# A change to a kernel

A Trainium2 kernel in raw Bass. Each change is traced through the code before it is run; then its result is given, and at the end why.

## The inputs

From the reference program:

~~~python
D_MODEL = 1024
BATCH = 1
SEQ = 512
DEPTH = 1
HEAD_DIM = 64
ATTN_GROUPS = ((128, 1), (512, 4), (2048, 16))
HEADS_PER_GROUP = 4
N_ATTN_HEADS = HEADS_PER_GROUP * len(ATTN_GROUPS)
ATTN_WIDTH = N_ATTN_HEADS * HEAD_DIM
ATTN_OUT_WIDTH = HEADS_PER_GROUP * HEAD_DIM
CONV_WIDTH = D_MODEL
CONV_K = 3
N_BUCKETS = 32
MAX_DISTANCE = 2048
N_EXPERTS = 32
TOP_K = 4
D_EXPERT = D_MODEL
SWIGLU_LIMIT = 7.0
SWIGLU_ALPHA = 1.702
MOE_BLOCK = 128
EPS = 1e-6
IN_SPLITS = (CONV_WIDTH, CONV_WIDTH, CONV_WIDTH, ATTN_WIDTH, ATTN_WIDTH, ATTN_WIDTH, D_MODEL, D_MODEL)
IN_WIDTH = sum(IN_SPLITS)
IN_CUTS = tuple(int(c) for c in np.cumsum(IN_SPLITS)[:-1])
kernel_name = "hybrid_gated_conv_dilated_attn_moe"
_drawn_inputs = setup_inputs
def setup_inputs(seed: int = 0) -> dict:
    key = jax.random.key(seed)
    ks = jax.random.split(key, 20)
    f32 = jnp.float32
    nrm = lambda k, shape, scale: jax.random.normal(k, shape, f32) * scale
    return {
        "x": nrm(ks[0], (BATCH, SEQ, D_MODEL), 1.0),
        "norm1_g": 1.0 + nrm(ks[1], (DEPTH, D_MODEL), 0.01),
        "w_in": nrm(ks[2], (DEPTH, D_MODEL, IN_WIDTH), D_MODEL ** -0.5),
        "q_norm_g": 1.0 + nrm(ks[3], (DEPTH, HEAD_DIM), 0.01),
        "k_norm_g": 1.0 + nrm(ks[4], (DEPTH, HEAD_DIM), 0.01),
        "rel_bias": nrm(ks[5], (N_BUCKETS, N_ATTN_HEADS), 0.1),
        "conv_w": nrm(ks[6], (DEPTH, CONV_K, CONV_WIDTH), CONV_K ** -0.5),
        "w_branch_conv": nrm(ks[7], (DEPTH, CONV_WIDTH, D_MODEL), CONV_WIDTH ** -0.5),
        "w_branch_attn": nrm(ks[8], (DEPTH, ATTN_OUT_WIDTH, D_MODEL), ATTN_OUT_WIDTH ** -0.5),
        "w_out": nrm(ks[9], (DEPTH, D_MODEL, D_MODEL), D_MODEL ** -0.5),
        "norm2_g": 1.0 + nrm(ks[10], (DEPTH, D_MODEL), 0.01),
        "w_router": nrm(ks[11], (DEPTH, D_MODEL, N_EXPERTS), D_MODEL ** -0.5),
        "b_router": nrm(ks[12], (DEPTH, N_EXPERTS), 0.01),
        "w_gate_up": nrm(ks[13], (DEPTH, N_EXPERTS, D_MODEL, 2 * D_EXPERT), D_MODEL ** -0.5),
        "b_gate_up": nrm(ks[14], (DEPTH, N_EXPERTS, 2 * D_EXPERT), 0.01),
        "w_down": nrm(ks[15], (DEPTH, N_EXPERTS, D_EXPERT, D_MODEL), D_EXPERT ** -0.5),
        "b_down": nrm(ks[16], (DEPTH, N_EXPERTS, D_MODEL), 0.01),
    }
def setup_inputs(seed=0):
    import zlib
    import numpy as np
    out = dict(_drawn_inputs(seed))
    spreads = {}
    factors = {'q_norm_g': 6.342, 'k_norm_g': 8.0, 'rel_bias': 2.986, 'b_gate_up': 8.0, 'b_down': 8.0}
    for name, (base, spread) in spreads.items():
        noise = np.random.default_rng([zlib.crc32(name.encode()), seed]).standard_normal(out[name].shape)
        drawn = base * np.exp(spread * noise) if base else spread * noise
        out[name] = __import__('jax').numpy.asarray(drawn.astype(out[name].dtype))
    for name, factor in factors.items():
        out[name] = (out[name] * factor).astype(out[name].dtype)
    return out
~~~

## The kernel

This version passes the check below. Parts that the changes do not touch are left out, as marked.

~~~python
import math
from contextlib import ExitStack
import numpy as np
import concourse.bass as bass
from concourse import mybir
F32 = mybir.dt.float32
F32R = mybir.dt.float32r
BF16 = mybir.dt.bfloat16
U32 = mybir.dt.uint32
ALU = mybir.AluOpType
ACT = mybir.ActivationFunctionType
AX = mybir.AxisListType
P = 128
D = 1024
S = 512
NB = S // P
KD = D // P
DH = 64
HPG = 4
NG = 3
NH = HPG * NG
QT = NH * DH // P
AW = NH * DH
NE = 32
TOPK = 4
LIMIT = 7.0
ALPHA = 1.702
EPS = 1e-6
BUCKETS = 32
WINDOWS = ((128, 1), (512, 4), (2048, 16))
MAXDIST = 2048
NEG = -1e30
NSH = 2 * NB - 1
VEC = 2 * P
MAXOVER = S * TOPK // (P + 1)
MAXBLK = NE + MAXOVER
NCOL = MAXBLK + 1
OUT_OF_RANGE = 1 << 14
RAW = 3
UN = 4
XRAW, XUN = 6, 8
CH = 2048
UH = CH // 2
AHEAD = 3
C_ID, C_TRI, C_BLK, C_ONE, C_IOTA = 0, 128, 256, 384, 512
C_TOK, C_RMOD, C_SPARE, C_REC = 640, 644, 645, 646
NREC = NB * TOPK
C_END = C_REC + NREC
FILL = 16
# ... lines 50 to 64 left out
def bucket(dist):
    exact = BUCKETS // 2
    d = np.maximum(dist.astype(np.float32), np.float32(1.0))
    large = exact + (np.log(d / np.float32(exact)) / np.float32(math.log(MAXDIST / exact))
                     * np.float32(BUCKETS - exact)).astype(np.int32)
    return np.where(dist < exact, dist, np.minimum(large, BUCKETS - 1))
def bucket_rows():
    n = np.arange(VEC) - (P - 1)
    rows = np.zeros((BUCKETS + 1, NSH + 2, VEC), np.float32)
    for v in range(NSH + 2):
        g = max(0, v - NSH + 1)
        window, dil = WINDOWS[g]
        dist = -NB * n + (NB - 1 - v if g == 0 else 0)
        ok = (dist >= 0) & (dist <= window) & (dist % dil == 0)
        rows[bucket(np.maximum(dist, 0)), v, np.arange(VEC)] = ok
        rows[BUCKETS, v] = np.where(ok, 0.0, NEG)
    return rows.reshape(BUCKETS + 1, -1)
def weight_chunks():
    order = [("q", i) for i in range(3)] + [("k", i) for i in range(3)] + [("v", i) for i in range(3)]
    for i in range(4):
        order += [("cc", i), ("cx", i), ("cb", i)]
    order += [("gc", 0), ("wba", 0), ("wbc", 0)]
    for i in range(1, 4):
        order += [("gc", i), ("wbc", i)]
    order += [("ga", i) for i in range(4)]
    order += [("wo", i) for i in range(4)]
    return order
CHUNKS = weight_chunks()
NF = len(CHUNKS)
UF = 2 * NF
CPE = 12
UPE = 2 * CPE
PAIRS = HPG // 2 * NB
IN_COL = {"cb": 0, "cc": D, "cx": 2 * D, "q": 3 * D, "k": 3 * D + AW, "v": 3 * D + 2 * AW,
# ... lines 99 to 101 left out
    def units(n):
        nonlocal unit
        for _ in range(n):
            steps.append(("unit", unit))
            unit += 1
# ... lines 107 to 121 left out
STEPS = front_steps()
# ... lines 123 to 142 left out
EVENTS = tile_events()
EV = {(kind, i): n for n, (kind, i, _, _) in enumerate(EVENTS)}
FREED = []
for _kind, _i, _bank, _eng in EVENTS:
    FREED.append((_eng, 1 + sum(e == _eng for e, _ in FREED)))
DONE = {}
# ... lines 149 to 151 left out
BEFORE = []
for _n, _e in enumerate(EVENTS):
    BEFORE.append(max((m for m in range(_n) if EVENTS[m][2] == _e[2]), default=None))
def hybrid_block(nc, x, norm1_g, w_in, q_norm_g, k_norm_g, rel_bias, conv_w, w_branch_conv,
# ... lines 156 to 158 left out
    with ctx:
        def sb(name, shape, dt=F32):
            return ctx.enter_context(nc.sbuf_tensor(name, shape, dt))
        def sem(name):
            return ctx.enter_context(nc.semaphore(name))
        vec_dram = nc.dram_tensor("toeplitz_vectors", (NH, (NSH + 2) * VEC), F32, kind="Internal").ap()
        h2_dram = nc.dram_tensor("expert_inputs", (S, D), F32, kind="Internal").ap()
        slot_dram = nc.dram_tensor("slot_records", (P * NCOL, 2), U32, kind="Internal").ap()
        ps = ctx.enter_context(nc.psum_tensor("ps", [P, 8, 512], F32))
        cst = sb("cst", [P, C_END])
# ... lines 169 to 174 left out
        ublk = sb("ublk", [P, NCOL + 2], U32)
# ... lines 176 to 184 left out
        work = sb("work", [P, 4 * D])
        with nc.sbuf_tensor("hT", [P, 2, KD, S], F32R) as hT:
# ... lines 187 to 198 left out
        gT = r1[:, 3 * D:3 * D + P]
        qk = r2[:, :].rearrange("p (j s) -> p j s", j=2 * QT)
        ya = r2[:, 0:4 * D].rearrange("p (k s) -> p k s", k=KD)
        x2 = r2[:, 0:4 * D].rearrange("p (b d) -> p b d", b=NB)
# ... lines 203 to 220 left out
        eb = tail[:, 1840:1840 + NCOL]
        off32 = tail[:, 1888:1920]
# ... lines 223 to 238 left out
        relm = work[0:BUCKETS + 1, 3584:3584 + NH]
        stage = work[0:34 + KD, 3600:3728]
        h2T = work[:, :].rearrange("p (k s) -> p k s", k=KD)
        act = work[:, 0:1024].rearrange("p (m n) -> p m n", m=2)
        g1b, u1b, sgb = work[:, 1024:1536], work[:, 1536:2048], work[:, 2048:2560]
        hot = work[:, 2560:3584].rearrange("p (e b n) -> p e b n", e=2, b=NB)
        byexp = work[:, 0:512].rearrange("p (b k e) -> p b k e", b=NB, k=TOPK)
        byoff = work[:, 512:1024].rearrange("p (b k e) -> p b k e", b=NB, k=TOPK)
        ov1 = work[:, 3072:3072 + MAXOVER * NE].rearrange("p (j e) -> p j e", e=NE)
        ov2 = work[:, 3584:3584 + MAXOVER * NE].rearrange("p (j e) -> p j e", e=NE)
        xTh, xTl = xT[:, 0:KD], xT[:, KD:2 * KD]
        aT = oT[:, :, :, :].rearrange("p a b (c n) -> p (a b c) n", n=P)
        aTh, aTl = aT[:, 0:KD], aT[:, KD:2 * KD]
        bk_A, bk_B, bk_D, bk_T = 0, 2, 4, 6
        x_in = [sem(f"x_in{b}") for b in range(NB)]
        c_in = sem("c_in")
        st_in = sem("st_in")
        bk_in = sem("bk_in")
        vec_out = sem("vec_out")
# ... lines 258 to 293 left out
        blocks_ok, offsets_pe, tables_ok, over_ok = [sem(n) for n in ("blocks_ok", "offsets_pe", "tables_ok", "over_ok")]
        down_bias_in, gates_ok, gT_pe, gT_ok, down_bias_pe, x2_biased = [
            sem(n) for n in ("down_bias_in", "gates_ok", "gT_pe", "gT_ok", "down_bias_pe", "x2_biased")]
# ... lines 297 to 307 left out
        act_ok = sem("act_ok")
        y_ok = sem("y_ok")
        y_out = sem("y_out")
        slots_set, slots_out, slots_in = sem("slots_set"), sem("slots_out"), sem("slots_in")
        places_ok, records_ok = sem("places_ok"), sem("records_ok")
        row_column_ok = sem("row_column_ok")
        out_set = sem("out_set")
        rows_free = sem("rows_free")
        BEGIN, ACT0, ACT1, ROWS0, ROWS1 = range(5)
        FIRST_ROWS = 3
        def tile(g, which):
            return 4 * g + (1 + which)
        def hi_tile(g, which):
            return 4 * g + which
        def unit_base(g):
            return UF if isinstance(g, int) and g == 0 else UPE * g + (UF - 8)
# ... lines 324 to 328 left out
        out_v = out[0:S].rearrange("(i b) d -> i b d", b=NB)
        h2_v = h2_dram.rearrange("(i b) d -> i b d", b=NB)
        def front_source(c):
            name, i = CHUNKS[c]
            cols = slice(256 * i, 256 * i + 256)
            if name == "wba":
                return w_ba_v
            if name == "wbc":
                return w_bc_v[:, :, cols]
            if name == "wo":
                return w_out_v[:, :, cols]
            return w_in_v[:, :, IN_COL[name] + 256 * i:IN_COL[name] + 256 * i + 256]
        def raw_unit(n, slot):
            half = raw[:, slot, UH * (n % 2):UH * (n % 2) + UH]
            if n < UF and CHUNKS[n // 2][0] == "wba":
                return raw[:, slot, :].rearrange("p (k n) -> p k n", k=2)[:, :, 512 * (n % 2):512 * (n % 2) + 512]
            return half
        def expert_raw(g, c):
            q = c if isinstance(g, int) and g == 0 else c - 4
            slot = (q + RAW) % XRAW
            nth = (CPE // XRAW) * g + (q // XRAW + 1)
            return (raw[:, slot, :] if slot < RAW else more_raw[:, slot - RAW, :]), slot, nth
        def expert_unit(i, j):
            slot = j % XUN
            if slot < UN:
                return (w_hi, w_lo)[i][:, slot, :]
            return zT[:, i, 2 * (slot - UN):2 * (slot - UN) + 2, :].rearrange("p k s -> p (k s)")
        def expert_pair(i, c):
            slot = 2 * c % XUN
            if slot < UN:
                return (w_hi, w_lo)[i][:, slot:slot + 2, :].rearrange("p u h -> p (u h)")
            return zT[:, i, 2 * (slot - UN):2 * (slot - UN) + 4, :].rearrange("p k s -> p (k s)")
        def packed(t, n):
            if n < UF and CHUNKS[n // 2][0] == "wba":
                return t[:, n % UN, :].rearrange("p (k n) -> p k n", k=2)
            return t[:, n % UN, :]
        def toeplitz(head, g):
            v0 = 0 if g == 0 else NSH + g - 1
            nv = NSH if g == 0 else 1
            base = vec_dram[head:head + 1, VEC * v0:VEC * v0 + 1]
            return bass.AP(base.tensor, base.offset, [[1, P], [VEC, nv], [1, P]])
        block = ctx.enter_context(nc.Block())
        @block.sync
        def _(sp):
            sp.dma_start(bk_sb, buckets).then_inc(bk_in, 16)
            sp.dma_start(relm[0:BUCKETS, :], rel_bias).then_inc(bk_in, 16)
            sp.dma_start(cst[:, :], consts).then_inc(c_in, 16)
            for b in range(NB):
                sp.dma_start(xin[:, b, :], x_v[:, b, :]).then_inc(x_in[b], 16)
            sp.wait_ge(records_ok, 1)
            sp.dma_start(slot_dram.rearrange("(p c) i -> p c i", p=P), slots[:, 2:NCOL + 2, :]).then_inc(slots_set, 16)
            sp.dma_start(stage[0:8, :], norm1_g[0].rearrange("(k p) -> k p", p=P)).then_inc(st_in, 16)
            sp.dma_start(stage[34:34 + KD, :], norm2_g[0].rearrange("(k p) -> k p", p=P)).then_inc(st_in, 16)
# ... lines 382 to 385 left out
            def load_front(c):
                if c >= RAW:
                    sp.wait_ge(split_lo, 2 * (c - RAW) + 2)
                dst = raw[:, c % RAW, :].rearrange("p (k n) -> p k n", k=2 if CHUNKS[c][0] == "wba" else KD)
                sp.dma_start(dst, front_source(c)).then_inc(rawin[c % RAW], 16)
# ... lines 391 to 399 left out
            for c in range(RAW, NF):
# ... lines 401 to 405 left out
                if CHUNKS[c] == ("wo", 3):
                    sp.wait_ge(merged_ok, KD)
                    for b in range(NB):
                        sp.dma_start(x2[:, b, :], x_v[:, b, :]).then_inc(x2_in, 16)
                    sp.dma_start(g2b, bass.AP(
                        norm2_g.tensor, norm2_g.offset, [[0, P], [1, D]])).then_inc(g2_in, 16)
                    sp.dma_start(wr_sb, w_router[0].rearrange("(k p) e -> p k e", p=P)).then_inc(wr_in, 16)
                    sp.dma_start(br_sb, bass.AP(b_router.tensor, b_router.offset, [[0, P], [1, NE]])).then_inc(wr_in, 16)
            def load_expert(g, c, e, first=False, what=None):
                dst, slot, _ = expert_raw(g, c)
                if not first:
# ... lines 417 to 460 left out
        def _(pe):
            def bank_free(ev):
                before = BEFORE[ev]
                if before is not None:
                    eng, n = FREED[before]
                    pe.wait_ge(freed[eng], n)
            def three(dst, a_hi, a_lo, b_hi, b_lo, start, stop):
                pe.matmul(dst, a_hi, b_hi, start=start, stop=False)
                pe.matmul(dst, a_hi, b_lo, start=False, stop=False)
                return pe.matmul(dst, a_lo, b_hi, start=False, stop=stop)
# ... lines 471 to 535 left out
            def square_sums(j):
                ev = EV[("ss", j)]
                bank_free(ev)
                pe.wait_ge(squares_ok, j + 1)
                pe.matmul(ps[:, EVENTS[ev][2], :], cst[:, C_BLK:C_BLK + P], yv[:, j % 2, :],
                          start=True, stop=True).then_inc(done, 1)
# ... lines 542 to 560 left out
            def turn(n):
                pe.wait_ge(probs_ok, 2 * n + 2)
                for c in range(6):
                    for e in range(2):
                        dst = ps[:, 4 + e, P * c:P * c + P] if c < 4 else ps[:, 6 + e, P * (c - 4):P * (c - 3)]
                        last = pe.transpose(dst, prob[:, e, P * c:P * c + P], ident)
                last.then_inc(probsT_pe, 1)
            def values(n):
                pair, b = divmod(n, NB)
                pe.wait_ge(probsT_a, n + 1)
                pe.wait_ge(probsT_d, n + 1)
                for c in range(6):
                    for e in range(2):
                        head = HPG * (0 if c < 4 else c - 3) + 2 * pair + e
                        src = pT[:, e, P * c:P * c + P] if c < 4 else pT23[:, e, P * (c - 4):P * (c - 3)]
                        last = pe.matmul(ps[DH * e:DH * e + DH, 7, 256:256 + P],
                                         v_sb[:, c if c < 4 else b, DH * head:DH * head + DH], src,
                                         start=(c == 0), stop=(c == 5))
                last.then_inc(values_pe, 1)
# ... lines 580 to 632 left out
            def turn_rows(half):
                for k in range(4):
                    last = pe.transpose(ps[:, bk_T + half, P * k:P * k + P],
                                        xs[:, 4 * half + k::KD], ident)
                last.then_inc(turned_pe, 1)
            def turn_act(half):
                for k in range(4):
                    last = pe.transpose(ps[:, bk_T + half, P * k:P * k + P], act[:, half, k::4], ident)
                last.then_inc(turned_pe, 1)
# ... lines 642 to 647 left out
            def gate_up(g, j):
                half, k = divmod(j, 8)
                base = bk_A + 2 * half
                wh, wl = expert_unit(0, j), expert_unit(1, j)
                pe.wait_ge(split_lo, unit_base(g) + (j + 1))
                if k == 0:
                    for s in range(2):
                        pe.matmul(ps[:, base + s, :], sel[:, bass.ds(g, 1), :],
                                  bpart[:, D * s + 512 * half:D * s + 512 * half + 512],
                                  start=True, stop=False)
                for s in range(2):
                    c = slice(512 * s, 512 * s + 512)
                    last = three(ps[:, base + s, :], xTh[:, k, :], xTl[:, k, :], wh[:, c], wl[:, c],
                                 False, k == KD - 1)
                last.then_inc(used, 1)
            def down(g, pos, k):
                wh, wl = expert_unit(0, pos), expert_unit(1, pos)
                pe.wait_ge(split_lo, unit_base(g) + (pos + 1))
                for s in range(2):
                    c = slice(512 * s, 512 * s + 512)
                    last = three(ps[:, bk_D + s, :], aTh[:, k, :], aTl[:, k, :], wh[:, c], wl[:, c],
                                 k == 0, k == KD - 1)
                last.then_inc(used, 1)
            def next_rows(g, half):
                if half == 0:
                    pe.wait_ge(xs_in, 16 * g + 32)
                    pe.wait_ge(turned_read, FIRST_ROWS if isinstance(g, int) and g == 0 else tile(g, ACT1))
                turn_rows(half)
            pe.wait_ge(turned_read, FIRST_ROWS)
            def down_bias(n):
                for b in range(NB):
                    last = pe.matmul(ps[:, bk_D + b, :], gT[NE * b:NE * b + NE, :],
                                     bdn[NE * b:NE * b + NE, 512 * n:512 * n + 512], start=True, stop=True)
                last.then_inc(down_bias_pe, 1)
            for j in range(16):
                gate_up(0, j)
                if j == 3:
                    pe.wait_ge(gates_ok, 1)
                    pe.transpose(ps[:, bk_D, 0:P], gmat.rearrange("p b e -> p (b e)"), ident).then_inc(gT_pe, 1)
                if j == 7:
                    pe.wait_ge(gT_ok, 1)
                    pe.wait_ge(down_bias_in, 16 * NB)
                    down_bias(0)
                if j == 11:
                    pe.wait_ge(x2_biased, 1)
                    down_bias(1)
            pe.wait_ge(x2_biased, 2)
            next_rows(0, 0)
            next_rows(0, 1)
            with pe.Fori(1, nblk) as g:
                pe.wait_ge(turned_read, tile(g, BEGIN))
                for j in range(16):
                    if j == 8:
                        pe.wait_ge(act_ok, 2 * g + 1)
                    gate_up(g, j)
                    if j == 1:
                        pe.wait_ge(act_ok, 2 * g)
                        turn_act(0)
                    if j == 3:
                        pe.wait_ge(act_ok, 2 * g + 1)
                        turn_act(1)
                pe.wait_ge(y_ok, 2 * g)
# ... lines 710 to 716 left out
            pe.wait_ge(turned_read, tile(nblk, BEGIN))
            pe.wait_ge(act_ok, 2 * nblk)
            turn_act(0)
            pe.wait_ge(act_ok, 2 * nblk + 1)
            turn_act(1)
            pe.wait_ge(y_ok, 2 * nblk)
# ... lines 723 to 726 left out
        def _(sc):
            def split(n):
                sc.wait_ge(rawin[(n // 2) % RAW], 16 * (n // 2 // RAW + 1))
                if n >= UN:
                    sc.wait_ge(used, n - UN + 1)
                nc.scalar.activation(packed(w_hi, n), raw_unit(n, (n // 2) % RAW), ACT.Copy).then_inc(split_hi, 1)
# ... lines 733 to 753 left out
            for kind, n in STEPS:
# ... lines 755 to 838 left out
                elif kind == "PV":
                    pair, b = divmod(n, NB)
                    sc.wait_ge(values_pe, n + 1)
                    nc.scalar.activation(oT[:, 0, pair, P * b:P * b + P][:, ::-1], ps[:, 7, 256:256 + P],
                                         ACT.Copy).then_inc(oT_hi, 1)
            def split_expert(g, c):
                chunk, slot, nth = expert_raw(g, c)
                sc.wait_ge(xraw_in[slot], 16 * nth)
                sc.wait_ge(used, unit_base(g) + (2 * c - XUN + 2))
                nc.scalar.activation(expert_pair(0, c), chunk, ACT.Copy).then_inc(split_hi, 2)
# ... lines 849 to 870 left out
            nblk = sc.value_load(ublk[0:1, NCOL:NCOL + 1], min_val=NE, max_val=MAXBLK)
            def turned(g, which, dst, bank):
                sc.wait_ge(turned_pe, tile(g, which))
                nc.scalar.activation(dst, ps[:, bank, :].rearrange("p (k n) -> p k n", n=P),
                                     ACT.Copy).then_inc(turned_hi, 1)
            def sigmoid(g, half):
                sc.wait_ge(used, unit_base(g) + (8 * half + 8))
                nc.scalar.activation(g1b, ps[:, bk_A + 2 * half, :], ACT.Relu, scale=-1.0,
                                     bias=stat[:, 24:25]).then_inc(gate_clamped, 1)
                sc.wait_ge(gate_clamped, 2 * g + half + 1)
                sc.wait_ge(act_ok, 2 * g + half + 1)
                nc.scalar.activation(sgb, g1b, ACT.Sigmoid, scale=-ALPHA,
                                     bias=stat[:, 25:26]).then_inc(sigmoid_ok, 1)
            def store_y(g, units, stored):
                sc.wait_ge(used, units)
                sc.wait_ge(rows_free, stored)
                sc.wait_ge(row_column_ok, stored)
                for s in range(2):
                    nc.scalar.activation(ysb[:, 512 * s:512 * s + 512], ps[:, bk_D + s, :],
                                         ACT.Copy, scale=uix[:, 2:3].bitcast(F32)).then_inc(y_ok, 1)
            for c in range(XUN // 2, 8):
                split_expert(0, c)
                if c == 6:
                    sigmoid(0, 0)
            split_expert(1, 0)
            split_expert(1, 1)
            turned(0, ROWS0, xTh[:, 0:4, :], bk_T)
            turned(0, ROWS1, xTh[:, 4:8, :], bk_T + 1)
            sigmoid(0, 1)
            with sc.Fori(1, nblk) as g:
                store_y(g, unit_base(g), g)
                for c in range(2, CPE):
                    split_expert(g, c)
                    if c == 2:
                        turned(g, ACT0, aTh[:, 0:4, :], bk_T)
                    if c == 3:
                        turned(g, ACT1, aTh[:, 4:8, :], bk_T + 1)
                    if c == 6:
                        sigmoid(g, 0)
                    if c == 10:
# ... lines 911 to 922 left out
        def _(ve):
            links = [0]
            def link(ins):
                links[0] += 1
                ins.then_inc(chain, 1)
                ve.wait_ge(chain, links[0])
            def split(n):
                ve.wait_ge(split_hi, n + 1)
                nc.vector.tensor_tensor(packed(w_lo, n), raw_unit(n, (n // 2) % RAW), packed(w_hi, n).bitcast(F32),
                                        ALU.subtract).then_inc(split_lo, 1)
            nc.vector.memset(stat[:, 24:25], LIMIT)
            nc.vector.memset(stat[:, 25:26], ALPHA * LIMIT)
# ... lines 935 to 939 left out
            nc.vector.tensor_copy(slots[:, :, 0], cst[:, C_SPARE:C_SPARE + 1].to_broadcast([P, NCOL + 2])
                                  ).then_inc(records_ok, 1)
            nc.vector.tensor_copy(rec[:, :, 0], cst[:, C_REC:C_END]).then_inc(records_ok, 1)
            ve.wait_ge(pe_small, 1)
            link(nc.vector.tensor_copy(small[:, :], ps[:, 7, 0:34 + KD]))
            nc.vector.tensor_scalar(small[:, 32:33], small[:, 32:33], DH ** -0.5, None, ALU.mult).then_inc(small_rd, 1)
            ve.wait_ge(rstd_s, 1)
            link(nc.vector.reciprocal(stat[:, 4:8], stat[:, 4:8]))
            for b in range(NB):
                nc.vector.tensor_scalar(xin[:, b, :], xin[:, b, :], stat[:, 4 + b:5 + b], None,
                                        ALU.mult).then_inc(xn_ok, 1)
            for n in range(AHEAD):
                split(n)
            ve.wait_ge(small_rd, 1)
            for k in range(KD):
                ve.wait_ge(hi_ok, k + 1)
                nc.vector.scalar_tensor_tensor(hT[:, 1, k, :], ps[:, k, :], small[:, k:k + 1],
                                               hT[:, 0, k, :].bitcast(F32), ALU.mult,
                                               ALU.subtract).then_inc(freed["dve"], 1)
            def convolve(m, t):
                u, y = cu[:, m, :], yv[:, m, :]
                tap = [small[:, 8 + KD * i + t:9 + KD * i + t] for i in range(3)]
                link(nc.vector.tensor_scalar(y, u, tap[2], None, ALU.mult))
                def add(dst, src, w):
                    link(nc.vector.scalar_tensor_tensor(dst, src, w, dst, ALU.mult, ALU.add))
                add(y[:, P:S], u[:, 0:S - P], tap[1])
                add(y[:, 1:P], u[:, S - P:S - 1], tap[1])
                add(y[:, 2 * P:S], u[:, 0:S - 2 * P], tap[0])
                y2, u2 = [a.rearrange("p (b n) -> p b n", b=NB) for a in (y, u)]
                nc.vector.scalar_tensor_tensor(y2[:, 0:2, 1:P], u2[:, 2:4, 0:P - 1], tap[0], y2[:, 0:2, 1:P],
                                               ALU.mult, ALU.add).then_inc(conv_ok, 1)
            for kind, n in STEPS:
                if kind == "unit":
# ... lines 973 to 993 left out
                    for m in range(2):
                        t = 2 * i + m
                        if name == "cx":
# ... lines 997 to 999 left out
                            nc.vector.tensor_tensor(cu[:, m, :], cu[:, m, :], ps[:, EVENTS[ev][2], :],
                                                    ALU.mult).then_inc(freed["dve"], 1)
                        if name == "cx" and m == 1:
                            ve.wait_ge(freed["dve"], FREED[ev][1])
# ... lines 1004 to 1006 left out
                        if name == "cb":
# ... lines 1008 to 1010 left out
                            nc.vector.tensor_tensor(yv[:, m, :], yv[:, m, :], ps[:, EVENTS[ev][2], :],
                                                    ALU.mult).then_inc(freed["dve"], 1)
                            ve.wait_ge(z_hi, t + 1)
                            nc.vector.tensor_tensor(zT[:, 1, t, :], yv[:, m, :], zT[:, 0, t, :].bitcast(F32),
                                                    ALU.subtract).then_inc(z_lo, 1)
                        if name == "wbc":
                            ev = EV[(name, t)]
# ... lines 1018 to 1021 left out
                            nc.vector.tensor_tensor(t1[:, t, :], cu[:, m, :], ps[:, EVENTS[ev][2], :],
                                                    ALU.mult).then_inc(freed["dve"], 1)
                        if name == "ga":
                            ve.wait_ge(freed["act"], FREED[EV[("ga", t)]][1])
# ... lines 1026 to 1028 left out
                            nc.vector.tensor_tensor(zT[:, 1, t, :], cu[:, m, :], zT[:, 0, t, :].bitcast(F32),
                                                    ALU.subtract).then_inc(merged_lo, 1)
                elif kind == "ss":
                    j = n
# ... lines 1033 to 1040 left out
                    if j < QT:
                        dst = dst[:, :, ::-1]
                    nc.vector.scalar_tensor_tensor(dst, a, g, b, ALU.mult, ALU.mult).then_inc(freed["dve"], 1)
                elif kind == "M":
                    pair, b = divmod(n, NB)
# ... lines 1046 to 1053 left out
                    link(nc.vector.tensor_tensor(prob[:, :, 512:768], ps[:, 6:8, 0:256],
                                                 tb23[:, heads].rearrange("p h g n -> p h (g n)"), ALU.add))
                    nc.vector.tensor_reduce(stat[:, 10:12], prob, AX.X, ALU.max).then_inc(logits_ok, 1)
                    ve.wait_ge(logits_ok, n + 1)
                    nc.vector.tensor_scalar(stat[:, 8:10], stat[:, 10:12], -1.0, None, ALU.mult).then_inc(negmax_ok, 1)
                    ve.wait_ge(exp_ok, 2 * n + 2)
                    nc.vector.reciprocal(stat[:, 14:16], stat[:, 12:14]).then_inc(recip_ok, 1)
# ... lines 1061 to 1063 left out
                elif kind == "PV":
# ... lines 1065 to 1067 left out
                    nc.vector.tensor_tensor(lo, ps[:, 7, 256:256 + P], hi.bitcast(F32),
                                            ALU.subtract).then_inc(oT_lo, 1)
            def split_expert(g, c):
                chunk, _, _ = expert_raw(g, c)
                ve.wait_ge(split_hi, unit_base(g) + (2 * c + 2))
                nc.vector.tensor_tensor(expert_pair(1, c), chunk, expert_pair(0, c).bitcast(F32),
                                        ALU.subtract).then_inc(split_lo, 2)
            ve.wait_ge(ssq, NB + 4 * NB)
            nc.vector.tensor_reduce(stat[:, 12:16], stat[:, 32:32 + 4 * NB].rearrange("p (b i) -> p b i", b=NB),
                                    AX.X, ALU.add).then_inc(sum_ok, 1)
            def half_turned(k):
                ve.wait_ge(h2T_pe, k + 1)
                nc.vector.tensor_scalar(h2T[:, k, :], ps[:, k, :], small[:, 34 + k:35 + k], None,
                                        ALU.mult).then_inc(h2T_d, 1)
            half_turned(1)
            ve.wait_ge(rstd_s, 2)
# ... lines 1084 to 1088 left out
            for b in range(NB):
                nc.vector.scalar_tensor_tensor(h2[:, b, :], x2[:, b, :], stat[:, 16 + b:17 + b], g2b,
                                               ALU.mult, ALU.mult).then_inc(h2_ok, 1)
            split_expert(0, 0)
            ve.wait_ge(logit_rows_pe, 1)
# ... lines 1094 to 1105 left out
            nc.vector.tensor_tensor(gate, top8[:, :, 0:TOPK], top8[:, :, 0:1].to_broadcast([P, NB, TOPK]),
                                    ALU.subtract).then_inc(top4_ok, 1)
            ve.wait_ge(top4_ok, 1)
            nc.vector.tensor_reduce(msk, ohk.rearrange("p b k e -> p b e k"), AX.X, ALU.add).then_inc(chosen_ok, 1)
# ... lines 1110 to 1113 left out
            def gates():
                ve.wait_ge(gate_exp_ok, 1)
                link(nc.vector.tensor_reduce(stat[:, 20:24], gate, AX.X, ALU.add))
                link(nc.vector.reciprocal(stat[:, 20:24], stat[:, 20:24]))
                link(nc.vector.tensor_tensor(gate, gate, stat[:, 20:24].unsqueeze(2).to_broadcast([P, NB, TOPK]),
                                             ALU.mult))
                nc.vector.tensor_copy(rec[:, :, 1].bitcast(F32).rearrange("p (b k) -> p b k", b=NB),
                                      gate).then_inc(records_ok, 1)
            def gates_by_expert():
                for b in range(NB):
                    last = nc.vector.tensor_tensor(ohk[:, b], ohk[:, b],
                                                   gate[:, b, :].unsqueeze(2).to_broadcast([P, TOPK, NE]), ALU.mult)
                link(last)
                nc.vector.tensor_reduce(gmat, ohk.rearrange("p b k e -> p b e k"), AX.X, ALU.add).then_inc(gates_ok, 1)
            def place_records():
                for b in range(NB):
                    last = nc.vector.tensor_tensor(byoff[:, b], ohk[:, b],
                                                   off32.unsqueeze(1).to_broadcast([P, TOPK, NE]), ALU.mult)
                link(last)
                link(nc.vector.tensor_reduce(o16, byoff.rearrange("p b k e -> p (b k) e"), AX.X, ALU.add))
                e16 = idxf[:, :, 0:TOPK]
                o16v, q16v = [t.rearrange("p (b k) -> p b k", b=NB) for t in (o16, q16[:, 0, :])]
                link(nc.vector.tensor_tensor(o16v, o16v, e16, ALU.subtract))
                for i in range(3):
                    last = nc.vector.tensor_scalar(q16[:, i, :], r16, (i + 1) * P + 0.5, None, ALU.is_gt)
                link(last)
                link(nc.vector.scalar_tensor_tensor(o16, o16, float(NE + 1), q16[:, 0, :], ALU.add, ALU.mult))
                link(nc.vector.tensor_tensor(o16v, o16v, e16, ALU.add))
                link(nc.vector.tensor_tensor(q16[:, 1, :], q16[:, 1, :], q16[:, 2, :], ALU.add))
                link(nc.vector.tensor_tensor(o16, o16, q16[:, 1, :], ALU.add))
                link(nc.vector.tensor_tensor(q16[:, 1, :], q16[:, 1, :], q16[:, 0, :], ALU.add))
                link(nc.vector.scalar_tensor_tensor(r16, q16[:, 1, :], -float(P), r16, ALU.mult, ALU.add))
                link(nc.vector.scalar_tensor_tensor(o16, r16, float(NCOL), o16, ALU.mult, ALU.add))
                nc.vector.tensor_scalar(record_at[:, :], o16, -float(NCOL + 1), None, ALU.add).then_inc(places_ok, 1)
            for e in range(2):
                nc.vector.tensor_tensor(hot[:, e], cst[:, C_IOTA:C_IOTA + P].unsqueeze(1).to_broadcast([P, NB, P]),
# ... lines 1150 to 1172 left out
            nc.vector.tensor_scalar(ublk[:, NCOL:NCOL + 1], ps[:, 3, 2 * NE - 1:2 * NE], float(NE), None,
                                    ALU.add).then_inc(blocks_ok, 1)
            for half in range(2):
                ve.wait_ge(turned_hi, half + 1)
                dst = xTl[:, 4 * half:4 * half + 4, :]
                nc.vector.tensor_tensor(dst, ps[:, bk_T + half, :].rearrange("p (k n) -> p k n", n=P),
                                        xTh[:, 4 * half:4 * half + 4, :].bitcast(F32),
                                        ALU.subtract).then_inc(turned_read, 1)
            split_expert(0, 2)
            place_records()
            gates()
            ve.wait_ge(blocks_ok, 2)
            nblk = ve.value_load(ublk[0:1, NCOL:NCOL + 1], min_val=NE, max_val=MAXBLK)
            def clamp_up(g, half):
                ve.wait_ge(used, unit_base(g) + (8 * half + 8))
                ve.wait_ge(act_ok, 2 * g + (half + 1))
                nc.vector.tensor_scalar(u1b, ps[:, bk_A + 2 * half + 1, :], LIMIT, -LIMIT, ALU.min,
                                        ALU.max).then_inc(up_clamped, 1)
            def activate(g, half):
                ve.wait_ge(sigmoid_ok, 2 * g + (half + 1))
                nc.vector.scalar_tensor_tensor(sgb, ps[:, bk_A + 2 * half, :], LIMIT, sgb, ALU.min,
                                               ALU.mult).then_inc(gate_up_ok, 1)
                ve.wait_ge(up_clamped, 2 * g + (half + 1))
                ve.wait_ge(gate_up_ok, 2 * g + (half + 1))
                ve.wait_ge(turned_pe, tile(g, ACT0 + half))
                nc.vector.scalar_tensor_tensor(act[:, half, :], u1b, 1.0, sgb, ALU.add,
                                               ALU.mult).then_inc(act_ok, 1)
            def turned(g, which, hi, lo, bank):
                ve.wait_ge(turned_hi, hi_tile(g, which))
                nc.vector.tensor_tensor(lo, ps[:, bank, :].rearrange("p (k n) -> p k n", n=P), hi.bitcast(F32),
                                        ALU.subtract).then_inc(turned_read, 1)
            ve.sem_inc(act_ok, 1)
            def add_down_bias(n):
                ve.wait_ge(down_bias_pe, n + 1)
                cols = slice(512 * n, 512 * n + 512)
                nc.vector.tensor_tensor(x2[:, :, cols], x2[:, :, cols], ps[:, bk_D:bk_D + NB, :],
                                        ALU.add).then_inc(x2_biased, 1)
            for c in range(3, 8):
                split_expert(0, c)
                if c == 3:
                    gates_by_expert()
                if c == 4:
                    ve.wait_ge(gT_pe, 1)
                    nc.vector.tensor_copy(gT, ps[:, bk_D, 0:P]).then_inc(gT_ok, 1)
                if c == 6:
                    add_down_bias(0)
                if c == 7:
                    clamp_up(0, 0)
                    activate(0, 0)
                    add_down_bias(1)
            split_expert(1, 0)
            split_expert(1, 1)
            turned(0, ROWS0, xTh[:, 0:4, :], xTl[:, 0:4, :], bk_T)
            turned(0, ROWS1, xTh[:, 4:8, :], xTl[:, 4:8, :], bk_T + 1)
            clamp_up(0, 1)
            activate(0, 1)
            with ve.Fori(1, nblk) as g:
                for c in range(2, CPE):
                    split_expert(g, c)
                    if c == 2:
                        turned(g, ACT0, aTh[:, 0:4, :], aTl[:, 0:4, :], bk_T)
                    if c == 3:
                        turned(g, ACT1, aTh[:, 4:8, :], aTl[:, 4:8, :], bk_T + 1)
                    if c == 6:
                        clamp_up(g, 0)
                    if c == 7:
# ... lines 1239 to 1251 left out
        def _(gp):
            links = [0]
            def link(ins):
                links[0] += 1
                ins.then_inc(pchain, 1)
                gp.wait_ge(pchain, links[0])
# ... lines 1258 to 1265 left out
            link(nc.gpsimd.tensor_tensor(braw, braw, btmp, ALU.subtract))
            nc.gpsimd.tensor_copy(bpart[2 * NE:3 * NE, :], braw[2 * NE:3 * NE, :]).then_inc(bias_parts_ok, 1)
            gp.wait_ge(bias_parts_ok, 1)
            link(nc.gpsimd.tensor_scalar(
# ... lines 1270 to 1272 left out
            gp.wait_ge(h2T_pe, KD)
            nc.gpsimd.memset(xs, 0.0).then_inc(xs_set, 1)
            last_token = gp.to_reg(S - 1)
            def gather(col=0):
                nc.gpsimd.indirect_dma_start(
                    out=xs, out_offset=None, in_=h2_dram,
                    in_offset=bass.IndirectOffsetOnAxis(ap=uix[:, col:col + 1], axis=0),
                    bounds_check=last_token, oob_is_err=False).then_inc(xs_in, 16)
# ... lines 1281 to 1286 left out
            gp.wait_ge(records_ok, 3)
            gp.wait_ge(slots_set, 16)
            for n in range(NREC):
                nc.gpsimd.indirect_dma_start(
                    out=slot_dram, out_offset=bass.IndirectOffsetOnAxis(ap=record_at[:, n:n + 1], axis=0),
                    in_=rec[:, n, :], in_offset=None).then_inc(slots_out, 16)
            gp.wait_ge(slots_out, 16 * NREC)
            gp.dma_start(slots[:, 2:NCOL + 2, :], slot_dram.rearrange("(p c) i -> p c i", p=P)).then_inc(slots_in, 16)
            jrow = cst[:, C_IOTA:C_IOTA + MAXOVER].unsqueeze(2).to_broadcast([P, MAXOVER, NE])
            erow = cst[:, C_IOTA:C_IOTA + NE].unsqueeze(1).to_broadcast([P, MAXOVER, NE])
            off_b = off32.unsqueeze(1).to_broadcast([P, MAXOVER, NE])
            inc_b = inc32.unsqueeze(1).to_broadcast([P, MAXOVER, NE])
            over = slice(NE, MAXBLK)
            def total(dst, src):
                w = NE
                while w > 2:
                    w //= 2
                    link(nc.gpsimd.tensor_tensor(src[:, :, 0:w], src[:, :, 0:w], src[:, :, w:2 * w], ALU.add))
                link(nc.gpsimd.tensor_tensor(dst, src[:, :, 0], src[:, :, 1], ALU.add))
            def over_experts():
                link(nc.gpsimd.tensor_tensor(ov1, jrow, off_b, ALU.subtract))
                link(nc.gpsimd.tensor_scalar(ov1, ov1, 0.5, None, ALU.is_gt))
                link(nc.gpsimd.tensor_tensor(ov2, jrow, inc_b, ALU.subtract))
                link(nc.gpsimd.tensor_scalar(ov2, ov2, 0.5, None, ALU.is_lt))
                link(nc.gpsimd.tensor_tensor(ov1, ov1, ov2, ALU.mult))
                link(nc.gpsimd.tensor_tensor(ov2, ov1, erow, ALU.mult))
                link(nc.gpsimd.tensor_copy(eb[:, 0:NE], cst[:, C_IOTA:C_IOTA + NE]))
                link(nc.gpsimd.memset(eb[:, MAXBLK:NCOL], 1.0))
                total(eb[:, over], ov2)
            def over_selectors():
                link(nc.gpsimd.tensor_scalar(sel[:, over, :], eb[0:3 * NE, over].unsqueeze(2).to_broadcast(
                    [3 * NE, MAXOVER, P]), cst[0:3 * NE, C_RMOD:C_RMOD + 1], None, ALU.is_equal))
                link(nc.gpsimd.tensor_scalar(eb, eb, 1.0, -1.0, ALU.max, ALU.add))
                nc.gpsimd.tensor_copy(ublk[:, 0:NCOL], eb).then_inc(over_ok, 1)
                gp.wait_ge(over_ok, 1)
            gp.wait_ge(blocks_ok, 2)
            nblk = gp.value_load(ublk[0:1, NCOL:NCOL + 1], min_val=NE, max_val=MAXBLK)
            but_one = gp.value_load(ublk[0:1, NCOL + 1:NCOL + 2], min_val=NE - 1, max_val=MAXBLK - 1)
            def gather_next(g):
                gp.wait_ge(turned_pe, tile(g, BEGIN))
                nc.gpsimd.tensor_copy(uix[:, 0:1], slots[:, bass.ds(g + 3, 1), 0]).then_inc(column_ok, 1)
                gp.wait_ge(column_ok, g)
                gp.sem_inc(gp_step, 1)
                gather()
            def scatter(g, earlier, outputs):
                gp.wait_ge(y_ok, earlier)
                nc.gpsimd.tensor_copy(uix[:, 1:3], slots[:, bass.ds(g, 1), :].rearrange("p o i -> p (o i)")
                                      ).then_inc(row_column_ok, 1)
                gp.wait_ge(y_ok, outputs)
                gp.wait_ge(row_column_ok, g)
                gp.sem_inc(gp_step, 1)
                nc.gpsimd.indirect_dma_start(
                    out=out, out_offset=bass.IndirectOffsetOnAxis(ap=uix[:, 1:2], axis=0),
                    in_=ysb, in_offset=None, compute_op=ALU.add).then_inc(y_out, 16)
            def stored(blocks):
                gp.wait_ge(y_out, 16 * blocks)
                gp.sem_inc(rows_free, 1)
            gp.wait_ge(slots_in, 16)
            gather_next(1)
            over_experts()
            gp.wait_ge(x2_biased, 2)
            for b in range(NB):
                gp.dma_start(out_v[:, b, :], x2[:, b, :]).then_inc(out_set, 16)
            gp.dma_start(out[S:S + P, :], x2[:, 0, :]).then_inc(out_set, 16)
            over_selectors()
            gp.wait_ge(out_set, 16 * (NB + 1))
            with gp.Fori(1, but_one) as before:
                g = before + 1
                scatter(g, 2 * before, 2 * before + 2)
                gather_next(g)
                stored(before)
            scatter(nblk, 2 * but_one, 2 * nblk)
            stored(but_one)
            scatter(nblk + 1, 2 * nblk, 2 * nblk + 2)
            gp.wait_ge(y_out, 16 * nblk)
INS = ["x", "norm1_g", "w_in", "q_norm_g", "k_norm_g", "rel_bias", "conv_w", "w_branch_conv", "w_branch_attn",
       "w_out", "norm2_g", "w_router", "b_router", "w_gate_up", "b_gate_up", "w_down", "b_down"]
def kernel(**inputs):
# ... lines 1365 to 1371 left out
    for name, a in given.items():
        arrays[f"in_{name}"] = a
        args.append(nc.dram_tensor(f"in_{name}", a.shape, mybir.dt.from_np(a.dtype), kind="ExternalInput").ap())
    args.append(nc.dram_tensor("out", (S + P, D), F32, kind="ExternalOutput").ap())
# ... lines 1376 to 1379 left out
~~~

## The check

Each version is built for the chip and then run in the instruction-level simulator with its race detector on. The run must end, and the outputs must be finite and agree with the reference within bounds. A version can fail by a data race, a semaphore race, a deadlock, NaN or inf, wrong values, a read of memory that it has not written, or a refusal by the build. The simulator fills memory that was never written with NaN and refuses most reads of bytes that still belong to an earlier tile.

## Change 1, to the kernel above

~~~diff
--- before.py
+++ after.py
@@ -245,7 +245,6 @@
         byexp = work[:, 0:512].rearrange("p (b k e) -> p b k e", b=NB, k=TOPK)
         byoff = work[:, 512:1024].rearrange("p (b k e) -> p b k e", b=NB, k=TOPK)
         ov1 = work[:, 3072:3072 + MAXOVER * NE].rearrange("p (j e) -> p j e", e=NE)
-        ov2 = work[:, 3584:3584 + MAXOVER * NE].rearrange("p (j e) -> p j e", e=NE)
         xTh, xTl = xT[:, 0:KD], xT[:, KD:2 * KD]
         aT = oT[:, :, :, :].rearrange("p a b (c n) -> p (a b c) n", n=P)
         aTh, aTl = aT[:, 0:KD], aT[:, KD:2 * KD]
@@ -676,24 +675,24 @@
             pe.wait_ge(turned_read, FIRST_ROWS)
             def down_bias(n):
                 for b in range(NB):
-                    last = pe.matmul(ps[:, bk_D + b, :], gT[NE * b:NE * b + NE, :],
+                    last = pe.matmul(ps[:, bk_A + 4 * (b // 2) + b % 2, :], gT[NE * b:NE * b + NE, :],
                                      bdn[NE * b:NE * b + NE, 512 * n:512 * n + 512], start=True, stop=True)
                 last.then_inc(down_bias_pe, 1)
             for j in range(16):
                 gate_up(0, j)
-                if j == 3:
+                if j == 9:
                     pe.wait_ge(gates_ok, 1)
                     pe.transpose(ps[:, bk_D, 0:P], gmat.rearrange("p b e -> p (b e)"), ident).then_inc(gT_pe, 1)
-                if j == 7:
+                if j == 13:
                     pe.wait_ge(gT_ok, 1)
                     pe.wait_ge(down_bias_in, 16 * NB)
+                    pe.wait_ge(act_ok, 2)
                     down_bias(0)
-                if j == 11:
-                    pe.wait_ge(x2_biased, 1)
-                    down_bias(1)
-            pe.wait_ge(x2_biased, 2)
             next_rows(0, 0)
             next_rows(0, 1)
+            pe.wait_ge(x2_biased, 1)
+            down_bias(1)
+            pe.wait_ge(x2_biased, 2)
             with pe.Fori(1, nblk) as g:
                 pe.wait_ge(turned_read, tile(g, BEGIN))
                 for j in range(16):
@@ -1179,6 +1178,7 @@
                                         xTh[:, 4 * half:4 * half + 4, :].bitcast(F32),
                                         ALU.subtract).then_inc(turned_read, 1)
             split_expert(0, 2)
+            split_expert(0, 3)
             place_records()
             gates()
             ve.wait_ge(blocks_ok, 2)
@@ -1205,27 +1205,26 @@
             def add_down_bias(n):
                 ve.wait_ge(down_bias_pe, n + 1)
                 cols = slice(512 * n, 512 * n + 512)
-                nc.vector.tensor_tensor(x2[:, :, cols], x2[:, :, cols], ps[:, bk_D:bk_D + NB, :],
-                                        ALU.add).then_inc(x2_biased, 1)
-            for c in range(3, 8):
+                x2v = x2[:, :, cols].rearrange("p (a b) n -> p a b n", a=2)
+                banks = ps[:, :, :].rearrange("p (a b) n -> p a b n", a=2)[:, :, 0:2, :]
+                nc.vector.tensor_tensor(x2v, x2v, banks, ALU.add).then_inc(x2_biased, 1)
+            for c in range(4, 8):
                 split_expert(0, c)
-                if c == 3:
+                if c == 4:
                     gates_by_expert()
-                if c == 4:
+                if c == 6:
                     ve.wait_ge(gT_pe, 1)
                     nc.vector.tensor_copy(gT, ps[:, bk_D, 0:P]).then_inc(gT_ok, 1)
-                if c == 6:
-                    add_down_bias(0)
-                if c == 7:
                     clamp_up(0, 0)
                     activate(0, 0)
-                    add_down_bias(1)
             split_expert(1, 0)
-            split_expert(1, 1)
+            add_down_bias(0)
             turned(0, ROWS0, xTh[:, 0:4, :], xTl[:, 0:4, :], bk_T)
             turned(0, ROWS1, xTh[:, 4:8, :], xTl[:, 4:8, :], bk_T + 1)
             clamp_up(0, 1)
             activate(0, 1)
+            add_down_bias(1)
+            split_expert(1, 1)
             with ve.Fori(1, nblk) as g:
                 for c in range(2, CPE):
                     split_expert(g, c)
@@ -1293,8 +1292,6 @@
             gp.wait_ge(slots_out, 16 * NREC)
             gp.dma_start(slots[:, 2:NCOL + 2, :], slot_dram.rearrange("(p c) i -> p c i", p=P)).then_inc(slots_in, 16)
             jrow = cst[:, C_IOTA:C_IOTA + MAXOVER].unsqueeze(2).to_broadcast([P, MAXOVER, NE])
-            erow = cst[:, C_IOTA:C_IOTA + NE].unsqueeze(1).to_broadcast([P, MAXOVER, NE])
-            off_b = off32.unsqueeze(1).to_broadcast([P, MAXOVER, NE])
             inc_b = inc32.unsqueeze(1).to_broadcast([P, MAXOVER, NE])
             over = slice(NE, MAXBLK)
             def total(dst, src):
@@ -1304,20 +1301,15 @@
                     link(nc.gpsimd.tensor_tensor(src[:, :, 0:w], src[:, :, 0:w], src[:, :, w:2 * w], ALU.add))
                 link(nc.gpsimd.tensor_tensor(dst, src[:, :, 0], src[:, :, 1], ALU.add))
             def over_experts():
-                link(nc.gpsimd.tensor_tensor(ov1, jrow, off_b, ALU.subtract))
+                link(nc.gpsimd.tensor_tensor(ov1, jrow, inc_b, ALU.subtract))
                 link(nc.gpsimd.tensor_scalar(ov1, ov1, 0.5, None, ALU.is_gt))
-                link(nc.gpsimd.tensor_tensor(ov2, jrow, inc_b, ALU.subtract))
-                link(nc.gpsimd.tensor_scalar(ov2, ov2, 0.5, None, ALU.is_lt))
-                link(nc.gpsimd.tensor_tensor(ov1, ov1, ov2, ALU.mult))
-                link(nc.gpsimd.tensor_tensor(ov2, ov1, erow, ALU.mult))
+                link(nc.gpsimd.memset(eb[:, MAXBLK:NCOL], 1.0))
                 link(nc.gpsimd.tensor_copy(eb[:, 0:NE], cst[:, C_IOTA:C_IOTA + NE]))
-                link(nc.gpsimd.memset(eb[:, MAXBLK:NCOL], 1.0))
-                total(eb[:, over], ov2)
-            def over_selectors():
+                total(eb[:, over], ov1)
+                link(nc.gpsimd.tensor_scalar(eb[:, over], eb[:, over], 1.0, float(NE), ALU.add, ALU.min))
                 link(nc.gpsimd.tensor_scalar(sel[:, over, :], eb[0:3 * NE, over].unsqueeze(2).to_broadcast(
                     [3 * NE, MAXOVER, P]), cst[0:3 * NE, C_RMOD:C_RMOD + 1], None, ALU.is_equal))
-                link(nc.gpsimd.tensor_scalar(eb, eb, 1.0, -1.0, ALU.max, ALU.add))
-                nc.gpsimd.tensor_copy(ublk[:, 0:NCOL], eb).then_inc(over_ok, 1)
+                nc.gpsimd.tensor_scalar(ublk[:, 0:NCOL], eb, -1.0, None, ALU.add).then_inc(over_ok, 1)
                 gp.wait_ge(over_ok, 1)
             gp.wait_ge(blocks_ok, 2)
             nblk = gp.value_load(ublk[0:1, NCOL:NCOL + 1], min_val=NE, max_val=MAXBLK)
@@ -1341,14 +1333,13 @@
             def stored(blocks):
                 gp.wait_ge(y_out, 16 * blocks)
                 gp.sem_inc(rows_free, 1)
-            gp.wait_ge(slots_in, 16)
-            gather_next(1)
-            over_experts()
             gp.wait_ge(x2_biased, 2)
             for b in range(NB):
                 gp.dma_start(out_v[:, b, :], x2[:, b, :]).then_inc(out_set, 16)
             gp.dma_start(out[S:S + P, :], x2[:, 0, :]).then_inc(out_set, 16)
-            over_selectors()
+            gp.wait_ge(slots_in, 16)
+            gather_next(1)
+            over_experts()
             gp.wait_ge(out_set, 16 * (NB + 1))
             with gp.Fori(1, but_one) as before:
                 g = before + 1
~~~

### Trace

1. The diff in order.
- The view `ov2` (work columns from 3584) goes.
- `down_bias` writes banks `bk_A + 4*(b//2) + b%2` = 0, 1, 4, 5 instead of 4 to 7.
- PE: the gate transpose moves from j=3 to j=9. `down_bias(0)` moves from j=7 to j=13 and gains `wait_ge(act_ok, 2)`. `down_bias(1)` and the wait for `x2_biased` 2 move behind both `next_rows`.
- DVE: `split_expert(0, 3)` is hoisted. `add_down_bias` reads four banks through a two-level view. `gates_by_expert`, the `gT` copy, `clamp_up`/`activate(0,0)`, both adds and `split_expert(1, 1)` move.
- Pool: `over_experts` counts with `inc32` only and absorbs the selectors. The x2 stores move in front of `gather_next(1)`.

2. Do writer and reader agree on banks? `ps` viewed as `(a b)` with a=2 is [P,2,4,512], and `[:, :, 0:2, :]` gives 0, 1, 4, 5. x2 blocks b=0..3 split into (a,b) = (0,0),(0,1),(1,0),(1,1). These match. There is one PSUM input and one SBUF input, and each matmul fills one bank with fp32. Legal and aligned.

3. Banks 0 and 1 at `down_bias(0)`: block 0 half 0 is read by the ACT Relu (bank 0), `clamp_up` (bank 1) and `activate` (bank 0). `act_ok` gets 1 from `ve.sem_inc` and reaches 2 at the end of `activate(0,0)`, which itself waited for `sigmoid_ok` 1, `up_clamped` 1 and `gate_up_ok` 1. All three reads are finished. Bank 4 held the transpose, and `gT_ok` covers its copy. Closed by the new `act_ok` wait together with `gT_ok`.

4. Is there a cycle up to j=13? `gate_up(0,9)` needs `split_lo` UF+10, which is DVE c=4. `gates_ok` follows that split. DVE c=5 and c=6 need ACT splits, which need `used` UF+6 and UF+8. `gT_pe` comes after j=9. ACT issues `sigmoid(0,0)` after its c=6. `gate_up(0,13)` needs UF+14, again c=6. ACT c=7 needs `used` UF+10. `split_expert(1,0)` and `(1,1)` on ACT need UF+12 and UF+14, both reached before PE stops at j=13. No cycle among the printed lines.

5. From j=14 on: DVE does c=7, `split_expert(1,0)` and `add_down_bias(0)`, then the two `turned`, `clamp_up`/`activate(0,1)` and `add_down_bias(1)`. PE does `next_rows` (`turned_pe` 4, 5), waits for `x2_biased` 1, issues `down_bias(1)`, and waits for 2. `gate_up(1,2)` needs `split_expert(1,1)`, which DVE issues after the second add, and that add needs only `down_bias(1)`. This closes. Whether SP has loaded block 1's chunk 0 before any wait for `over_ok` is in left-out lines (load_expert and the SP loop), so nothing is claimed there.

6. Who else touches banks 4 and 5 around `down_bias(1)`? ACT's loop starts with `store_y(g, unit_base(g), g)`. At g=1 this waits for `used` >= unit_base(1) = 24 + UF - 8 = UF+16, for `rows_free` 1 and for `row_column_ok` 1, then reads `ps[:, bk_D + s, :]`, banks 4 and 5. `used` UF+16 comes from `gate_up(0,15)`. The bias matmuls increment only `down_bias_pe`, and `down_bias(1)` now stands behind `gate_up(0,15)`. So the `used` wait does not cover it.

7. Do ACT's earlier waits cover it? Before this read ACT passes `turned(0, ROWS0)` (`turned_pe` 4), `turned(0, ROWS1)` (`turned_pe` 5) and `sigmoid(0,1)` (`used` UF+16, `gate_clamped` 2, `act_ok` 2). In the old order PE did `wait_ge(x2_biased, 2)` before `next_rows(0, 0)`, so `turned_pe` 4 implied that both bias matmuls and both adds were done. In the new order the two `turn_rows` come before `down_bias(1)`, so `turned_pe` 5 implies only `down_bias(0)`. `act_ok` 2 is `activate(0,0)`, earlier still.

8. Could `rows_free` or `row_column_ok` bring the order? In Pool's printed tail, the first loop trip (before=1) calls `scatter(2, 2, 4)`, which waits for `y_ok` 2 before its copy increments `row_column_ok`. `y_ok` 2 comes from `store_y(1)` itself. `stored(1)` follows that scatter. So the values that let `store_y(1)` through must come from before that tail or from another engine in a left-out line. No printed Pool increment after `wait_ge(x2_biased, 2)` supplies them in time. ACT itself never waits for `x2_biased` or `down_bias_pe` in these lines.

9. The resulting pairs: PE writes banks 4 and 5 in `down_bias(1)` over all 128 partitions while ACT may read them in `store_y(1)`. DVE's `add_down_bias(0)` and `add_down_bias(1)` reads of the same banks are also unordered with ACT's reads. The Trainium skill's PSUM page says any two different engines on one bank and quadrant at once collide, reads against reads included, and that software must order them. That the dummy value is never scattered (the first scatter waits for `y_ok` 4) does not remove the overlap.

10. Remaining places. Old `over_experts` chose e with off < j <= inc, value e+1. The new count of inc_e < j, plus 1, gives the same e+1 for occupied j. Past the total it gives 33, cut to 32, in range. `eb[:, MAXBLK:NCOL]` is 1, minus 1 is 0, as before. `total` halves 32 to 16, 8, 4, 2 within `ov1`, chained by `link`. The `ublk` columns are written under `over_ok`. Values hold.

11. Pool order: `x2_biased` 2 needs `xs_in` 32, and `gather_next(1)` supplies only the following gather, since it waits for `turned_pe` 5. Moving it later makes no cycle: PE reaches the 48 wait at `next_rows` of g=1. `gather_next(1)` still has `slots_in` in front of it.

12. Weighing: bank arithmetic, values and the printed wait graph hold. Moving `next_rows` ahead of `down_bias(1)` removed the only printed chain ordering ACT's first `store_y` after the bias accesses to banks 4 and 5. That gap exists on every schedule in terms of ordering, and the race detector should report it. A hang through SP's hidden load order is only possible. The forecast is a data race on PSUM banks 4 and 5.

Verdict before the run: it fails with a data race (chance of passing: 13 in 100).

### Result

The version failed with a data race.

~~~text
PsumBankConflict: PSUM bank conflict (core 0): Activation READ(ps) and the earlier DVE READ(ps) both use PSUM bank 4, partitions 0-31, and nothing orders them: the earlier instruction is DVE instruction #392 and engine Activation is only synchronized with DVE instructions through #390.
Prior Instruction I-5702 : DVE TensorTensor wait:S[down_bias_pe]>=1 out=[dt.float32@r2_set:[[6144, 128], [1024, 4], [1, 512]]] in=[dt.float32@r2_set:[[6144, 128], [1024, 4], [1, 512]], dt.float32@ps_set:[[4096, 128], [2048, 2], [1, 1024]]] op=AluOpType.add  update:S[x2_biased]++1
Current Instruction I-4752 : ACT Activation wait:S[row_column_ok]>=R[Activation_Activation___fori_4740_i_snap_4743] out=[dt.float32@r1_set+1024:[[4096, 128], [1, 512]]] in=[dt.float32@ps_set+2048:[[4096, 128], [1, 512]], 0, dt.float32@uix_set+2:[[4, 128], [1, 1]], 0] func=ActivationFunctionType.Copy  update:S[y_ok]++1
~~~

## Trying a fix

Steps 6, 7 and 9 found it. DVE #392, waiting for `down_bias_pe` 1, is `add_down_bias(0)`; Activation, synchronized only through #390, is `store_y(1)` on bank 4. ACT must wait for `x2_biased` 2 before its loop, keeping the new PE order and also covering `down_bias(1)`.

~~~diff
--- before.py
+++ after.py
@@ -897,4 +897,5 @@
             turned(0, ROWS1, xTh[:, 4:8, :], bk_T + 1)
             sigmoid(0, 1)
+            sc.wait_ge(x2_biased, 2)
             with sc.Fori(1, nblk) as g:
                 store_y(g, unit_base(g), g)
~~~

`x2_biased` 2 follows both DVE adds, and the second add follows `down_bias(1)`, so every bias access to banks 4 and 5 precedes `store_y(1)`. All that the second add needs from ACT, up to `sigmoid(0, 1)`, is issued before the new wait, so no cycle is visible. The remaining risk is a second fault hidden by the first, such as later reuse of `inc32` or SP's left-out order around `over_ok`. A pass is likely. Chance of passing: 86 in 100.

The patched version passed the check.

The pass confirms that ACT's missing wait was the fault. It does not test the `down_bias(1)` pair by itself, and the patched version was not run on a chip. The patch cures the fault and keeps every line of the change. It gives up the overlap of ACT's first `store_y`, and the splits queued behind it, with the second add. Moving PE's waits for `x2_biased` back before `next_rows` would not do by itself. DVE's two `turned(0, ...)` now stand before `add_down_bias(1)` and need `next_rows`, so PE's wait for `x2_biased` 2 would never end.

## Why change 1 failed

The deciding rule is in the Trainium skill's PSUM page: two engines on one bank and quadrant must be ordered, reads included. Before the change PE's wait for both adds stood in front of `next_rows(0, 0)`, and ACT took that order over through `turned_pe`. That page measured wrong data for colliding ScalarE and VectorE reads, and the DVE read feeds `x2`, then `out`. A chip would be harmed if the two overlap; not run.

The trace in hindsight. The forecast was right, and by the real cause. Steps 6 and 7 decided it, and both hold. Step 9 named the reported kind of pair, DVE reads against ACT reads. Its first pair, `down_bias(1)` writes against ACT, is not in the message, but follows from the same missing wait, and the patched version orders it too.

Step 4 has its `used` counts wrong, each too high by 2. With `XUN` = 8, `unit_base(g) + (2 * c - XUN + 2)` gives UF+4 and UF+6 for c=5 and c=6, UF+8 for c=7, and UF+10 and UF+12 for `split_expert(1,0)` and `(1,1)`. These waits are met earlier than the step assumed, so its finding of no cycle stands.

Steps 5 and 8 rested partly on left-out lines: the loads of block 1, and whichever line first raises `row_column_ok` and `rows_free`. The message settles the second doubt, since ACT had passed that wait without being synchronized with the DVE add. Step 10's value e+1 rests on left-out constants.

To carry over. When a PE step is moved behind instructions whose semaphore another engine waits on, list what that semaphore used to imply, and check each later reader of the same PSUM banks, reads against reads included.
